# A change to a kernel

A Trainium2 kernel in raw Bass. Each change is traced through the code before it is run; then its result is given, and at the end why.

## The inputs

From the reference program:

~~~python
D_MODEL = 1024
BATCH = 1
SEQ = 512
DEPTH = 2
N_MIXERS = 4
EXPAND = 2
D_INNER = EXPAND * D_MODEL
NORM_EPS = 1e-6
ROPE_THETA = 10000.0
Q_BLOCK = 128
A_HEADS = 16
A_HEAD_DIM = D_INNER // A_HEADS
A_IDX_HEADS = 16
A_IDX_DIM = 64
A_TOPK_MAX = 256
A_SPLITS = (A_HEADS * A_HEAD_DIM, A_HEAD_DIM, A_HEAD_DIM, A_IDX_HEADS * A_IDX_DIM, A_IDX_DIM, A_IDX_HEADS, D_INNER)
B_HEADS = 16
B_HEAD_DIM = D_INNER // B_HEADS
B_CONFIGS = ((128, 1), (512, 4), (2048, 16))
C_HEADS = 8
C_QK_DIM = D_MODEL // C_HEADS
C_V_DIM = D_INNER // C_HEADS
C_CHUNK = 128
C_SPLITS = (C_HEADS * C_QK_DIM, C_HEADS * C_QK_DIM, D_INNER, D_INNER)
D_HEADS = 16
D_K_DIM = D_INNER // D_HEADS
D_V_DIM = D_INNER // D_HEADS
D_CHUNK = 64
kernel_name = "hybrid_dsa_dilated_retnet_hgrn2_trunk"
_drawn_inputs = setup_inputs
def setup_inputs(seed: int = 0) -> dict:
    key = jax.random.key(seed)
    ks = jax.random.split(key, 13)
    a_cols = sum(A_SPLITS)
    c_cols = sum(C_SPLITS)
    na, nb_, nc, nd = (_n_layers_of(m) for m in range(N_MIXERS))
    def w(k, shape, fan_in):
        return jax.random.normal(k, shape, jnp.float32) * (fan_in ** -0.5)
    return {
        "x": jax.random.normal(ks[0], (BATCH, SEQ, D_MODEL), jnp.float32),
        "norm_g": 1.0 + 0.02 * jax.random.normal(ks[1], (DEPTH, D_MODEL), jnp.float32),
        "final_g": 1.0 + 0.02 * jax.random.normal(ks[2], (D_MODEL,), jnp.float32),
        "a_w_in": w(ks[3], (na, D_MODEL, a_cols), D_MODEL),
        "a_w_out": w(ks[4], (na, D_INNER, D_MODEL), D_INNER),
        "b_w_in": w(ks[5], (nb_, D_MODEL, 4 * D_INNER), D_MODEL),
        "b_w_out": w(ks[6], (nb_, D_INNER, D_MODEL), D_INNER),
        "c_w_in": w(ks[7], (nc, D_MODEL, c_cols), D_MODEL),
        "c_w_out": w(ks[8], (nc, D_INNER, D_MODEL), D_INNER),
        "d_w_in": w(ks[9], (nd, D_MODEL, 4 * D_INNER), D_MODEL),
        "d_w_out": w(ks[10], (nd, D_INNER, D_MODEL), D_INNER),
        "hgrn_lb_logits": 0.5 * jax.random.normal(ks[11], (DEPTH, D_INNER), jnp.float32),
    }
def setup_inputs(seed=0):
    import zlib
    import numpy as np
    out = dict(_drawn_inputs(seed))
    spreads = {}
    factors = {'norm_g': 4.63, 'final_g': 2.786}
    for name, (base, spread) in spreads.items():
        noise = np.random.default_rng([zlib.crc32(name.encode()), seed]).standard_normal(out[name].shape)
        drawn = base * np.exp(spread * noise) if base else spread * noise
        out[name] = __import__('jax').numpy.asarray(drawn.astype(out[name].dtype))
    for name, factor in factors.items():
        out[name] = (out[name] * factor).astype(out[name].dtype)
    return out
~~~

## The kernel

This version passes the check below. Parts that the changes do not touch are left out, as marked.

~~~python
from contextlib import ExitStack
import numpy as np
import concourse.bass as bass
from concourse import mybir
F32 = mybir.dt.float32
F32R = mybir.dt.float32r
ALU = mybir.AluOpType
ACT = mybir.ActivationFunctionType
P = 128
D_MODEL, SEQ, D_INNER = 1024, 512, 2048
KT = D_MODEL // P
QB = SEQ // P
HEADS, HEAD_DIM = 16, 128
IDX_HEADS, IDX_DIM = 16, 64
IDX_TILES = IDX_HEADS * IDX_DIM // P
TOP_K = min(256, SEQ // 4)
NORM_EPS = 1e-6
SCALE = HEAD_DIM ** -0.5
IDX_SCALE = IDX_HEADS ** -0.5 * IDX_DIM ** -0.5
NEG = -3e38
CONFIGS = ((128, 1), (512, 4), (2048, 16))
OFF = [P * i * (i + 1) // 2 for i in range(QB)]
COLS = P * QB * (QB + 1) // 2
T_OFF = [0, SEQ, SEQ + 3 * P, SEQ + 5 * P]
LATE_GATES = 2
EARLY_GATES = HEADS - LATE_GATES
G_IK = 0
G_IQ = [1, 2, 3, 6, 7, 8, 9, 10]
G_V, G_K = 5, 11
G_Z = [4] + list(range(12, 12 + EARLY_GATES - 2))
G_Q = [G_Z[-1] + 1] + list(range(G_Z[-1] + 3, G_Z[-1] + 2 + HEADS + LATE_GATES))
G_Z += [G_Q[0] + 1] + G_Q[HEADS:]
G_OUT = [G_Q[-1] + 1, 0]
G_B = G_OUT[0] + HEADS
G_OUT[1] = G_B + 4 * HEADS
TILES = G_OUT[1] + HEADS
SLOTS = 3
N_B = G_OUT[0]
PROJECTIONS = N_B + 4 * HEADS
BANK = [n % 2 for n in range(PROJECTIONS)]
BANK[2:6] = [3, 0, 4, 1]
BANK[N_B:] = [(0, 1, 7)[i % 3] for i in range(4 * HEADS)]
TURN = [BANK[:n].count(BANK[n]) for n in range(PROJECTIONS)]
R_IQ, R_K = 1, 1 + IDX_TILES
R_Q = R_K + 1
R_B = R_Q + HEADS
assert TOP_K == P == 8 * HEADS and T_OFF[-1] + P == COLS
ALL = slice(0, SEQ)
CHOOSING = slice(TOP_K, SEQ)
M_ORDER = (0, 1, 2, 3, 4, 6, 7, 5)
POOL_OUT, DVE_OUT = (2, 4, 6), (0, 1, 3, 5, 7)
POOL_SQUARES = 6
HALVES = (slice(0, SEQ // 2), slice(SEQ // 2, SEQ))
SUM_BANKS, SPREAD_BANKS = (0, 2), (1, 3)
S_BANK, T_BANK = 2, 5
FREE_BLOCKS = (2, 3, 4)
BEGUN_BLOCKS = FREE_BLOCKS + (1,)
IQ_STEPS = range(3, IDX_TILES)
VECTOR_HEADS = range(HEADS, 2 * HEADS - 1)
CUT = OFF[3]
PARTS = (((0, 2, 0, 1), (2, 2, 3, 3)), ((1, 2, 2, 2), (3, 1, 7, 1)), ((2, 2, 5, 3),), ((3, 1, 9, 1),))
def turned_before(n):
    by_vector = sum(x in VECTOR_HEADS for x in range(n))
    return n - by_vector, by_vector
def n_of(g):
    return g if g < G_OUT[0] else g - HEADS
def build(nc, xT, x_rows, gains, weights, rope_tables, dilated_bias, causal_bias, ident_in, outT):
    with ExitStack() as ctx:
        def sb(name, shape, dt=F32):
            return ctx.enter_context(nc.sbuf_tensor(name, shape, dt))
        def sem(name):
            return ctx.enter_context(nc.semaphore(name))
        ps = ctx.enter_context(nc.psum_tensor("ps", [P, 8, SEQ], F32))
# ... lines 74 to 132 left out
        w_hi_ready, w_lo_ready, early_lo_ready, tile_done = (
            sem("w_hi_ready"), sem("w_lo_ready"), sem("early_lo_ready"), sem("tile_done"))
# ... lines 135 to 146 left out
        bank_read = {b: sem(f"bank_read{b}") for b in (0, 1, 3, 4, 7)}
# ... lines 148 to 155 left out
        scores_done, scores_read, exp_done, inv_ready, probs_ready = (
            sem("scores_done"), sem("scores_read"), sem("exp_done"), sem("inv_ready"), sem("probs_ready"))
        blocks_turned, turned_hi_ready, turned_lo_ready = (
            sem("blocks_turned"), sem("turned_hi_ready"), sem("turned_lo_ready"))
        probs_turned, pT_hi_ready, pT_lo_ready, o_done, gated_ready = (
            sem("probs_turned"), sem("pT_hi_ready"), sem("pT_lo_ready"), sem("o_done"), sem("gated_ready"))
# ... lines 162 to 164 left out
        def landed(g):
            return 16 * (g // 2 + 1)
        def hi_count(g):
            return g + 2
        def lo_count(g):
            return g - 1
        def wait_for_tile(eng, g):
            if g < 2:
                eng.wait_ge(early_lo_ready, 3 - g)
            else:
                eng.wait_ge(w_lo_ready, lo_count(g))
# ... lines 176 to 178 left out
            def load_tile(g):
                if g >= 2:
                    wait_for_tile(sp, g - 2)
                sp.dma_start(w_raw[:, g % 2, :], weights[g]).then_inc(w_landed[g % 2], 16)
            def load_rows(i):
                sp.dma_start(rows[:, 2 * i:2 * i + 2, :], x_rows[i]).then_inc(rows_landed[i], 16)
# ... lines 185 to 213 left out
        def _(pe):
            def sum_squares():
                pe.wait_ge(squares_added, KT - 1)
                pe.matmul(ps[:, S_BANK, :], ones[:, :], square_sum[:, :], start=True, stop=True).then_inc(sum_done, 1)
            def sum_last_squares(half):
                added = KT if half == 0 else POOL_SQUARES
                pe.wait_ge(residual_ready, 3 * KT + SUM_BANKS[half] + 1)
                for at in range(added, KT + 1):
# ... lines 222 to 227 left out
                    for i in range(half * QB // 2, (half + 1) * QB // 2):
                        last = pe.matmul(ps[:, SUM_BANKS[half], i:i + 1], of[:, i * P:(i + 1) * P], ones[:, 0:1],
                                         start=(at == added and i % 2 == 0), stop=(at == KT and i % 2 == 1))
                last.then_inc(sum_done, 1)
            def spread_last(half):
                pe.wait_ge(diagonal_ready, QB + (half + 1) * QB // 2)
                tokens = HALVES[half]
                pe.wait_ge(residual_ready, 3 * KT + SPREAD_BANKS[half] + 1)
                pe.matmul(ps[:, SPREAD_BANKS[half], tokens], ones[:, :], square_sum[:, tokens], start=True,
                          stop=True).then_inc(spread_done, 1)
            def spread(bank, diagonals):
                pe.wait_ge(diagonal_ready, diagonals)
                pe.matmul(ps[:, bank, :], ones[:, :], square_sum[:, :], start=True, stop=True).then_inc(spread_done, 1)
            def step(g, at, tokens=ALL):
                k = M_ORDER[at]
                blk = slice(k * P, (k + 1) * P)
# ... lines 244 to 247 left out
                if at == KT - 1:
                    last.then_inc(tile_done, 1)
            def project(g, part=range(KT), tokens=ALL, u_after=None):
                n = n_of(g)
                if 0 in part:
                    if TURN[n]:
                        pe.wait_ge(bank_read[BANK[n]], TURN[n])
                    wait_for_tile(pe, g)
                for at in part:
                    if u_after is not None:
                        pe.wait_ge(u_lo_ready, u_after + at + 1)
                    step(g, at, tokens)
            def turn_iw():
                pe.wait_ge(iwT_ready, 1)
                pe.wait_ge(ident_landed, 16)
                for i in range(1, QB):
                    last = pe.transpose(ps[:, T_BANK, (i - 1) * IDX_HEADS:i * IDX_HEADS],
                                        iwT[:, i * P:(i + 1) * P], ident[0:IDX_HEADS, 0:IDX_HEADS])
                last.then_inc(iw_turned, 1)
            def index_scores(t):
                pe.wait_ge(rope_lo_ready, t + R_IQ + 1)
                if t == 0:
                    pe.wait_ge(rstd_ready, 1)
                    pe.wait_ge(iw_ready, 1)
                    pe.wait_ge(bank_read[3], 1)
                    pe.wait_ge(bank_read[4], 1)
                for s, head in enumerate((first_head, second_head)):
                    for kk, i in enumerate((3, 2, 1)):
# ... lines 276 to 279 left out
                        pe.matmul(out, head[:, t % 2, qs], ik[:, 0, ks], start=True, stop=False)
                        pe.matmul(out, head[:, t % 2, qs], ik[:, 1, ks], start=False, stop=True).then_inc(idx_done, 1)
            def turn_v(g):
                n = n_of(g)
                pe.wait_ge(bank_read[BANK[n]], TURN[n] + 1)
                for j in range(QB):
                    last = pe.transpose(ps[:, T_BANK + 1, j * P:(j + 1) * P], v_f[:, j * P:(j + 1) * P], ident[:, :])
                last.then_inc(v_turned, 1)
            def scores(n, slot, r):
                pe.wait_ge(rope_lo_ready, r + 1)
                for kk, i in enumerate((3, 2, 1, 0)):
                    if n:
                        pe.wait_ge(scores_read, n * QB - QB + (1, 2, 4, 4)[kk])
                    at = 2 * P if i == 0 else 0
                    out = ps[:, S_BANK + max(i, 1) - 1, at:at + (i + 1) * P]
                    qs, ks = slice(i * P, (i + 1) * P), slice(0, (i + 1) * P)
                    pe.matmul(out, q_hi[:, slot, qs], k_hi[:, ks], start=True, stop=False)
                    pe.matmul(out, q_hi[:, slot, qs], k_lo[:, ks], start=False, stop=False)
                    last = pe.matmul(out, q_lo[:, slot, qs], k_hi[:, ks], start=False, stop=True)
                    if i != 1:
                        last.then_inc(scores_done, 1)
            def turn_probs(n):
                pe.wait_ge(probs_ready, n * QB + QB)
                if n:
                    pe.wait_ge(gated_ready, n)
                for b, js in enumerate(((0,), (1,), (2, 3))):
                    for j in js:
                        for i in range(j, QB):
                            at = T_OFF[j] - T_OFF[js[0]] + (i - j) * P
                            src = OFF[i] + j * P
                            last = pe.transpose(ps[:, T_BANK + b, at:at + P], probs[:, src:src + P], ident[:, :])
                    last.then_inc(probs_turned, 1)
            def output_by_parts(n):
                pe.wait_ge(gated_ready, n)
                number = turned_before(n)[1]
                for j, parts in enumerate(PARTS):
                    vs = slice(j * P, (j + 1) * P)
                    for i, count, block, step in parts:
                        pe.wait_ge(turned_lo_ready, 2 * number + (1 if block + (count - 1) * step < 6 else 2))
                        out = ps[:, T_BANK, i * P:(i + count) * P]
                        hi, lo = (t[:, :].rearrange("p (b c) -> p b c", c=P)[:, block:block + (count - 1) * step + 1:step, :]
                                  for t in (pT_hi, pT_lo))
                        pe.matmul(out, v_hi[:, vs], hi, start=(j == 0 and i == 0), stop=False)
                        pe.matmul(out, v_hi[:, vs], lo, start=False, stop=False)
                        last = pe.matmul(out, v_lo[:, vs], hi, start=False, stop=(i + count == QB and j == QB - 1))
                last.then_inc(o_done, 1)
            def output(n):
                for j in range(QB):
                    pe.wait_ge(pT_lo_ready, turned_before(n)[0] * 3 + min(j, 2) + 1)
                    out = ps[:, T_BANK, j * P:SEQ]
                    vs, cols = slice(j * P, (j + 1) * P), slice(T_OFF[j], T_OFF[j] + SEQ - j * P)
                    pe.matmul(out, v_hi[:, vs], pT_hi[:, cols], start=(j == 0), stop=False)
                    pe.matmul(out, v_hi[:, vs], pT_lo[:, cols], start=False, stop=False)
                    last = pe.matmul(out, v_lo[:, vs], pT_hi[:, cols], start=False, stop=(j == QB - 1))
                last.then_inc(o_done, 1)
            def out_block(layer, t, m, tokens, first, final):
                g = G_OUT[layer] + t
                blk = slice(m * P, (m + 1) * P)
                out, hi, lo = ps[:, m, tokens], o_his[t % 4], o_los[t % 4]
                pe.matmul(out, w_hi[:, g % SLOTS, blk], hi[:, tokens], start=first, stop=False)
                pe.matmul(out, w_hi[:, g % SLOTS, blk], lo[:, tokens], start=False, stop=False)
                return pe.matmul(out, w_lo[:, g % SLOTS, blk], hi[:, tokens], start=False, stop=final)
            def wait_for_head(layer, t):
                wait_for_tile(pe, G_OUT[layer] + t)
                pe.wait_ge(o_lo_ready, layer * HEADS + t + 1)
            def out_projection(layer, t):
                wait_for_head(layer, t)
                for m in M_ORDER:
                    if layer and t == 0 and m in BEGUN_BLOCKS:
                        continue
                    if t == 0 and m in bank_read:
                        pe.wait_ge(bank_read[m], BANK[0:N_B + layer * 4 * HEADS].count(m))
                    if t == 0 and m == T_BANK:
                        pe.wait_ge(gated_ready, (layer + 1) * HEADS)
                    end = layer == 1 and t == HEADS - 3
                    last = out_block(layer, t, m, ALL, t == 0, end)
                    if end and m != M_ORDER[-1]:
                        last.then_inc(y_done, 1)
                last.then_inc(tile_done, 1)
            def last_out_projections(layer, tokens, ends):
                for at, m in enumerate(M_ORDER):
                    if layer:
                        pe.wait_ge(residual_ready, (2 if ends else 1) * KT + at + 1)
                    last = out_block(layer, HEADS - 2, m, tokens, layer == 1, False)
                    if ends and m == M_ORDER[-1]:
                        last.then_inc(tile_done, 1)
                    last = out_block(layer, HEADS - 1, m, tokens, False, True)
                    if ends and m == M_ORDER[-1]:
                        last.then_inc(tile_done, 1)
                    else:
                        last.then_inc(y_done, 1)
                    if not ends:
                        continue
                    if layer and at == 4:
                        sum_last_squares(0)
            def head_a(hd):
                query, attend, finish = hd < HEADS + LATE_GATES, 2 <= hd < HEADS + 2, 3 <= hd < HEADS + 3
                if attend:
                    scores(hd - 2, hd % 2, R_Q + hd - 2)
                if query:
                    project(G_Q[hd], range(2 if hd == 3 else 0, KT // 2))
                if finish:
                    output(hd - 3)
                end = KT - 2 if hd == HEADS + 1 else KT
                if query:
                    project(G_Q[hd], range(KT // 2, end))
                if hd == 2:
                    project(G_Q[hd + 1], range(0, 2))
                if attend:
                    turn_probs(hd - 2)
                if end < KT:
                    project(G_Q[hd], range(end, KT))
            def first_head_b():
                project(G_B, u_after=KT)
                project(G_B + 1, range(0, 6))
                sum_squares()
                project(G_B + 1, range(6, KT))
                project(G_B + 2)
                project(G_B + 3)
                turn_v(G_B + 2)
            def head_b(hd):
                n, tile = HEADS + hd - 1, G_B + 4 * hd
                scores(n, 0, R_B + 2 * hd - 1)
                for g in range(tile, tile + 3):
                    project(g)
                project(tile + 3, range(0, 2 if hd == HEADS - 1 else KT))
                output_by_parts(n)
                if hd < HEADS - 1:
                    turn_v(tile + 2)
            def last_head():
                n, tile = 2 * HEADS - 1, G_OUT[1]
                scores(n, 0, R_B + 2 * HEADS - 1)
                turn_v(tile - 2)
                project(tile - 1, range(2, KT))
                wait_for_head(1, 0)
                for m in FREE_BLOCKS:
                    out_block(1, 0, m, ALL, True, False)
                pe.wait_ge(v_lo_ready, HEADS + 1)
                pe.wait_ge(bank_read[7], BANK.count(7))
                turn_probs(n)
                pe.wait_ge(bank_read[1], BANK.count(1))
                out_block(1, 0, 1, ALL, True, False)
                output(n)
            pe.wait_ge(ones_ready, 1)
            pe.wait_ge(early_lo_ready, 1)
            for at in range(KT // 2):
                pe.wait_ge(u_lo_ready, at + 1)
                step(G_IK, at)
            wait_for_tile(pe, G_IQ[0])
            for at in range(KT // 2):
                step(G_IQ[0], at, CHOOSING)
            wait_for_tile(pe, G_IK)
            for at in range(KT // 2, KT):
                pe.wait_ge(u_lo_ready, at + 1)
                step(G_IK, at)
                step(G_IQ[0], at, CHOOSING)
            project(G_IQ[1], tokens=CHOOSING)
            turn_iw()
            project(G_IQ[2], range(0, 5), tokens=CHOOSING)
            spread(S_BANK, QB)
            project(G_IQ[2], range(5, KT), tokens=CHOOSING)
            project(G_Z[0])
            project(G_V)
            index_scores(0)
            for t in IQ_STEPS:
# ... lines 445 to 453 left out
            for z in range(3, EARLY_GATES - 1):
                project(G_Z[z])
            pe.wait_ge(v_lo_ready, 1)
            head_a(0)
            project(G_Z[EARLY_GATES - 1])
            for hd in range(1, HEADS + 3):
                head_a(hd)
            for t in range(HEADS - 2):
                out_projection(0, t)
            for t in (HEADS - 2, HEADS - 1):
                wait_for_head(0, t)
            last_out_projections(0, ALL, True)
            pe.wait_ge(residual_ready, 2)
            first_head_b()
            for hd in range(1, HEADS):
                head_b(hd)
            last_head()
            for t in range(HEADS - 2):
                out_projection(1, t)
            for t in (HEADS - 2, HEADS - 1):
                wait_for_head(1, t)
            for half, tokens in enumerate(HALVES):
                last_out_projections(1, tokens, half == 1)
            spread_last(0)
            sum_last_squares(1)
            spread_last(1)
        @block.scalar
        def _(act):
            def split_w(g):
                act.wait_ge(w_landed[g % 2], landed(g))
                if g >= SLOTS:
                    act.wait_ge(tile_done, g - SLOTS + 1)
                act.activation(w_hi[:, g % SLOTS, :], w_raw[:, g % 2, :], ACT.Copy).then_inc(w_hi_ready, 1)
            def split_u(layer, m):
                act.activation(u_hi[:, m, :], h[:, m, :], ACT.Copy,
                               scale=gain[:, layer * KT + m:layer * KT + m + 1]).then_inc(u_hi_ready, 1)
            def norm():
                for at, m in enumerate(M_ORDER):
                    act.wait_ge(residual_ready, at + 1)
                    split_u(1, m)
                    act.activation(square[:, at, :], h[:, m, :], ACT.Square).then_inc(squares_ready, 1)
                    if at == 5:
                        split_w(G_B + 1)
            def last_norm(half):
                tokens = HALVES[half]
                for at, m in enumerate(M_ORDER):
                    act.wait_ge(residual_ready, (2 + half) * KT + at + 1)
                    act.activation(square[:, at, tokens], h[:, m, tokens], ACT.Square).then_inc(squares_ready, 1)
                    if half and at == 5:
                        last_root(0)
                for at in POOL_OUT:
                    m = M_ORDER[at]
                    act.activation(h[:, m, tokens], h[:, m, tokens], ACT.Copy,
                                   scale=gain[:, 2 * KT + m:2 * KT + m + 1]).then_inc(out_half, 1)
            def last_root(half):
                blocks = slice(half * QB // 2, (half + 1) * QB // 2)
                act.wait_ge(sum_done, 2 + half)
                root(root_turned[:, blocks], ps[:, SUM_BANKS[half], blocks])
            def square_rows(i):
                act.wait_ge(rows_landed[i], 16)
                act.activation(rows[:, 2 * i:2 * i + 2, :], rows[:, 2 * i:2 * i + 2, :], ACT.Square,
                               accum_out=row_sums[:, i:i + 1]).then_inc(rows_summed, 1)
            def root(out, sums):
                act.activation(out, sums, ACT.Sqrt, scale=1.0 / D_MODEL, bias=eps[:, 0:1]).then_inc(root_ready, 1)
            def rope_hi(r, out):
                act.wait_ge(rotated_ready, r + 1)
                act.activation(out, rotated[:, r % 2, :], ACT.Copy).then_inc(rope_hi_ready, 1)
# ... lines 521 to 528 left out
            def relu(t):
                for s in range(2):
                    for kk, i in enumerate((3, 2, 1)):
                        act.wait_ge(idx_done, 6 * t + 3 * s + kk + 1)
                        bank = ps[:, (S_BANK, T_BANK)[s] + i - 1, 0:(i + 1) * P]
                        act.activation(bank, bank, ACT.Relu).then_inc(rel_ready, 1)
            def v_part(vn):
                act.wait_ge(v_turned, vn + 1)
                act.activation(v_hi[:, :], ps[:, T_BANK + 1, :], ACT.Copy).then_inc(v_hi_ready, 1)
            def silu(z, row, g):
                n = n_of(g)
                act.wait_ge(bank_read[BANK[n]], TURN[n] + 1)
                act.activation(gated[:, row, :], z_f[:, :], ACT.Silu).then_inc(silu_ready, 1)
            def exps(n):
                by_tensor, by_vector = turned_before(n)
                if by_vector:
                    act.wait_ge(blocks_turned, by_vector)
                elif by_tensor:
                    act.wait_ge(probs_turned, by_tensor * 3)
                for kk, i in enumerate((3, 2, 1, 0)):
                    act.wait_ge(scores_read, n * QB + kk + 1)
                    cols = slice(OFF[i], OFF[i] + (i + 1) * P)
                    act.activation(probs[:, cols], neg_s[:, cols], ACT.Exp, bias=neg_max[:, i:i + 1], scale=-1.0,
                                   accum_out=den[:, i:i + 1]).then_inc(exp_done, 1)
            def probs_hi(n):
                for b, (at, end) in enumerate(((0, T_OFF[1]), (T_OFF[1], T_OFF[2]), (T_OFF[2], COLS))):
                    act.wait_ge(probs_turned, turned_before(n)[0] * 3 + b + 1)
                    act.activation(pT_hi[:, at:end], ps[:, T_BANK + b, 0:end - at],
                                   ACT.Copy).then_inc(pT_hi_ready, 1)
            def turned_hi(n):
                act.wait_ge(blocks_turned, turned_before(n)[1] + 1)
                act.wait_ge(o_done, n)
                for part in (slice(0, CUT), slice(CUT, COLS)):
                    act.activation(pT_hi[:, part], turned[:, part], ACT.Copy).then_inc(turned_hi_ready, 1)
            def split_o(layer, t):
                act.wait_ge(gated_ready, layer * HEADS + t + 1)
                act.wait_ge(tile_done, G_OUT[layer] + (t - 2 if t < 4 else t - 3))
                act.activation(o_his[t % 4], gated[:, t, :], ACT.Copy).then_inc(o_hi_ready, 1)
            def head_a(hd):
                attend, rope = 2 <= hd < HEADS + 2, 1 <= hd < HEADS + 1
                if 0 < hd < HEADS + LATE_GATES:
                    split_w(G_Q[hd] + 2)
                if attend:
                    exps(hd - 2)
                if rope:
                    rope_hi(R_Q + hd - 1, q_hi[:, (hd - 1) % 2, :])
                if hd > HEADS:
                    z = hd - LATE_GATES - 1
                    silu(z, z, G_Z[z])
                if attend:
                    probs_hi(hd - 2)
            def head_b(hd):
                n, tile, r = HEADS + hd - 1, G_B + 4 * hd, R_B + 2 * hd
                if hd:
                    exps(n)
                    split_w(tile + 2)
                    split_w(tile + 3)
                    turned_hi(n)
                rope_hi(r, q_hi[:, 0, :])
                split_w(tile + 4)
                rope_hi(r + 1, k_hi[:, :])
                split_w(tile + 5)
                if hd < HEADS - 1:
                    silu(n + 1, hd, tile + 3)
                    act.preload_act_table(ACT.Exp)
                    v_part(hd + 1)
                else:
                    exps(n + 1)
                    v_part(hd + 1)
                    split_o(1, 0)
                    silu(n + 1, hd, tile + 3)
                    probs_hi(n + 1)
            def out_projections(layer):
                for t in range(HEADS):
                    if t < HEADS - 2:
                        split_o(layer, t + 2)
                    if t == HEADS - 3:
                        act.preload_act_table(ACT.Sqrt)
                    if G_OUT[layer] + t + 2 < TILES and t < HEADS - 1:
                        split_w(G_OUT[layer] + t + 2)
            act.dma_start(h[:, 0, :], xT[0:P, :]).then_inc(x_landed[0], 16)
            act.dma_start(gain[:, :], gains).then_inc(gain_landed, 16)
            act.preload_act_table(ACT.Sqrt)
            half = D_MODEL // 2
            act.wait_ge(first_half_landed, 16)
            act.activation(w_hi[:, 0, 0:half], w_raw[:, 0, 0:half], ACT.Copy).then_inc(w_hi_ready, 1)
            act.wait_ge(gain_landed, 16)
            for m in (0, 1, 2, 3):
                act.wait_ge(x_landed[m], 16)
# ... lines 618 to 667 left out
            act.preload_act_table(ACT.Exp)
            for hd in range(2, HEADS + 2):
                head_a(hd)
            split_o(0, 0)
            head_a(HEADS + 2)
            split_o(0, 1)
            out_projections(0)
            norm()
            split_w(G_B + 2)
            split_w(G_B + 3)
            act.wait_ge(sum_done, 1)
            root(rstd[:, :], ps[:, S_BANK, :])
            act.preload_act_table(ACT.Exp)
            for hd in range(HEADS):
                head_b(hd)
            split_o(1, 1)
            out_projections(1)
            last_norm(0)
            last_norm(1)
            last_root(1)
            for half in range(2):
                for at in POOL_OUT:
                    m, tokens = M_ORDER[at], HALVES[half]
                    act.wait_ge(out_pool, half * len(POOL_OUT) + POOL_OUT.index(at) + 1)
                    act.dma_start(outT[m * P:(m + 1) * P, tokens], h[:, m, tokens]).then_inc(out_stored, 16)
        @block.vector
        def _(dve):
            def norm():
                for at, m in enumerate(M_ORDER):
                    if at < KT - 1:
                        dve.wait_ge(y_done, at + 1)
                    else:
                        dve.wait_ge(tile_done, G_OUT[0] + HEADS)
                    dve.tensor_tensor(h[:, m, :], ps[:, m, :], h[:, m, :], ALU.add).then_inc(residual_ready, 1)
                    if at:
                        dve.wait_ge(u_hi_ready, KT + at)
                        u_part(1, at - 1)
                dve.wait_ge(u_hi_ready, 2 * KT)
                u_part(1, KT - 1)
            def last_residual(half, at):
# ... lines 708 to 712 left out
                else:
                    dve.wait_ge(tile_done, G_OUT[1] + HEADS)
                dve.tensor_tensor(h[:, m, tokens], ps[:, m, tokens], h[:, m, tokens],
                                  ALU.add).then_inc(residual_ready, 1)
# ... lines 717 to 723 left out
            def last_copy(half):
                dve.wait_ge(spread_done, 2 + half)
                dve.tensor_copy(rstd[:, HALVES[half]], ps[:, SPREAD_BANKS[half], HALVES[half]]).then_inc(rstd_ready, 1)
            def last_scale(half, at):
                m, tokens = M_ORDER[at], HALVES[half]
                dve.scalar_tensor_tensor(out=h[:, m, tokens], in0=h[:, m, tokens],
                                         scalar=gain[:, 2 * KT + m:2 * KT + m + 1], in1=ps[:, SPREAD_BANKS[half], tokens],
                                         op0=ALU.mult, op1=ALU.mult).then_inc(out_dve, 1)
            def u_part(layer, at):
                m = M_ORDER[at]
                dve.scalar_tensor_tensor(out=u_lo[:, m, :], in0=h[:, m, :],
                                         scalar=gain[:, layer * KT + m:layer * KT + m + 1],
                                         in1=u_hi[:, m, :].bitcast(F32), op0=ALU.mult,
                                         op1=ALU.subtract).then_inc(u_lo_ready, 1)
            def split_early(g, part, count):
                dve.wait_ge(w_hi_ready, count)
                dve.tensor_tensor(w_lo[:, g, part], w_raw[:, g, part], w_hi[:, g, part].bitcast(F32),
                                  ALU.subtract).then_inc(early_lo_ready, 1)
            def inverse_of_rows(done):
                dve.wait_ge(root_ready, done)
                dve.reciprocal(inv_turned[:, :], root_turned[:, :]).then_inc(inv_turned_ready, 1)
            def diagonal(blocks):
                for i in blocks:
                    dve.tensor_scalar(square_sum[:, i * P:(i + 1) * P], ident[:, :], inv_turned[:, i:i + 1], None,
                                      ALU.mult).then_inc(diagonal_ready, 1)
            def scale_tables():
                for s in range(2):
                    dve.tensor_tensor(scaled[:, s, :], table[:, s, :], rstd[:, :], ALU.mult).then_inc(tables_scaled, 1)
            def scale_values(g):
                n = n_of(g)
                dve.wait_ge(tile_done, g + 1)
                dve.tensor_tensor(v_f[:, :], ps[:, BANK[n], :], rstd[:, :], ALU.mult).then_inc(bank_read[BANK[n]], 1)
            def scale_gate(z, g):
                n = n_of(g)
                dve.wait_ge(tile_done, g + 1)
                if z:
                    dve.wait_ge(silu_ready, z)
                dve.tensor_tensor(z_f[:, :], ps[:, BANK[n], :], rstd[:, :], ALU.mult).then_inc(bank_read[BANK[n]], 1)
            def first_rope():
                n, half = n_of(G_B), P // 2
                dve.wait_ge(tile_done, G_B + 1)
                dve.tensor_tensor(by_sin[0:half, :], ps[half:P, BANK[n], :], table[half:P, 1, :], ALU.mult)
                dve.tensor_tensor(by_sin[half:P, :], ps[0:half, BANK[n], :], table[0:half, 1, :], ALU.mult)
                dve.tensor_tensor(by_cos[:, :], ps[:, BANK[n], :], table[:, 0, :], ALU.mult).then_inc(
                    bank_read[BANK[n]], 1)
                dve.wait_ge(bank_read[BANK[n]], TURN[n] + 1)
                dve.tensor_tensor(rotated[:, 0, :], by_cos[:, :], by_sin[:, :], ALU.add).then_inc(first_ready, 1)
            def scale_first(rows_of, done):
                dve.wait_ge(first_ready, done)
                dve.tensor_tensor(rotated[rows_of, 0, :], rotated[rows_of, 0, :], rstd[rows_of, :],
                                  ALU.mult).then_inc(rotated_ready, 1)
            def rope(r, g):
                n, half = n_of(g), P // 2
                dve.wait_ge(tile_done, g + 1)
                dve.wait_ge(rotated_ready, r)
                for out, other in ((slice(0, half), slice(half, P)), (slice(half, P), slice(0, half))):
                    dve.tensor_tensor(by_sin[out, :], ps[other, BANK[n], :], scaled[other, 1, :], ALU.mult)
                dve.tensor_tensor(by_cos[:, :], ps[:, BANK[n], :], scaled[:, 0, :], ALU.mult).then_inc(
                    bank_read[BANK[n]], 1)
                dve.wait_ge(bank_read[BANK[n]], TURN[n] + 1)
                dve.wait_ge(rope_lo_ready, r - 1)
                dve.tensor_tensor(rotated[:, r % 2, :], by_cos[:, :], by_sin[:, :],
                                  ALU.add).then_inc(rotated_ready, 1)
            def index_products(g, tokens, parts):
# ... lines 788 to 793 left out
                dve.tensor_tensor(by_cos[rows_of, tokens], ps[rows_of, BANK[n], tokens], table[rows_of, 2, tokens],
                                  ALU.mult).then_inc(bank_read[BANK[n]], 1)
                dve.wait_ge(bank_read[BANK[n]], TURN[n] + 1)
            def index_rope(t):
                r = R_IQ + t
                dve.wait_ge(tile_done, G_IQ[t] + 1)
                dve.wait_ge(rotated_ready, r)
                index_products(G_IQ[t], CHOOSING, 4)
# ... lines 802 to 825 left out
            def mask_scores(n, bias, offset):
                for kk, i in enumerate((3, 2, 1, 0)):
                    if i:
                        if n:
                            dve.wait_ge(exp_done, n * QB + kk + 1 - QB)
                        dve.wait_ge(scores_done, n * 3 + kk + 1)
                    elif n:
                        dve.wait_ge(exp_done, n * QB)
                    at = 2 * P if i == 0 else 0
                    width = (i + 1) * P
                    dve.tensor_tensor_reduce(neg_s[:, OFF[i]:OFF[i] + width],
                                             ps[:, S_BANK + max(i, 1) - 1, at:at + width],
                                             bias[:, offset(i):offset(i) + width], -SCALE, -NEG, ALU.add, ALU.min,
                                             neg_max[:, i:i + 1]).then_inc(scores_read, 1)
            def invert(n):
                dve.wait_ge(exp_done, n * QB + QB)
                dve.reciprocal(inv_den[:, :], den[:, :]).then_inc(inv_ready, 1)
            def turn_blocks(n):
                number = turned_before(n)[1]
                dve.wait_ge(probs_ready, n * QB + QB)
                if number:
                    dve.wait_ge(turned_hi_ready, 2 * number)
                    dve.wait_ge(turned_lo_ready, 2 * number)
                source, target = (t[:, :].rearrange("p (b c) -> p b c", c=P) for t in (probs, turned))
                for rows_at in range(0, P, 32):
                    for cols_at in range(0, P, 32):
                        last = dve.transpose(target[cols_at:cols_at + 32, :, rows_at:rows_at + 32],
                                             source[rows_at:rows_at + 32, :, cols_at:cols_at + 32])
                last.then_inc(blocks_turned, 1)
            def probs_lo(n):
                for b, (at, end) in enumerate(((0, T_OFF[1]), (T_OFF[1], T_OFF[2]), (T_OFF[2], COLS))):
                    dve.wait_ge(pT_hi_ready, turned_before(n)[0] * 3 + b + 1)
                    dve.tensor_tensor(pT_lo[:, at:end], ps[:, T_BANK + b, 0:end - at],
                                      pT_hi[:, at:end].bitcast(F32), ALU.subtract).then_inc(pT_lo_ready, 1)
            def v_part(vn):
                dve.wait_ge(v_hi_ready, vn + 1)
                dve.tensor_tensor(v_lo[:, :], ps[:, T_BANK + 1, :], v_hi[:, :].bitcast(F32),
                                  ALU.subtract).then_inc(v_lo_ready, 1)
            def gate(n, row):
                dve.wait_ge(o_done, n + 1)
                dve.wait_ge(silu_ready, n + 1)
                dve.tensor_tensor(gated[:, row, :], ps[:, T_BANK, :], gated[:, row, :],
                                  ALU.mult).then_inc(gated_ready, 1)
            def split_o(layer, t):
                dve.wait_ge(o_hi_ready, layer * HEADS + t + 1)
                dve.tensor_tensor(o_los[t % 4], gated[:, t, :], o_his[t % 4].bitcast(F32),
                                  ALU.subtract).then_inc(o_lo_ready, 1)
            def head_a(hd):
                attend, roped, finish = 2 <= hd < HEADS + 2, 1 <= hd < HEADS + 1, 3 <= hd < HEADS + 3
                if attend:
                    mask_scores(hd - 2, bias_a, lambda i: OFF[i])
                if roped:
                    rope(R_Q + hd - 1, G_Q[hd - 1])
                if attend:
                    invert(hd - 2)
                if hd > HEADS:
                    z = hd - LATE_GATES - 1
                    scale_gate(z, G_Z[z])
                if finish:
                    gate(hd - 3, hd - 3)
                if attend:
                    probs_lo(hd - 2)
            def head_b(hd):
                n, tile, r = HEADS + hd - 1, G_B + 4 * hd, R_B + 2 * hd
                if hd:
                    mask_scores(n, bias_b, lambda i: SEQ - (i + 1) * P)
                    invert(n)
                    turn_blocks(n)
                    rope(r, tile)
                rope(r + 1, tile + 1)
                scale_values(tile + 2)
                if hd < HEADS - 1:
                    scale_gate(n + 1, tile + 3)
                    if hd:
                        gate(n, hd - 1)
                    v_part(hd + 1)
                else:
                    gate(n, hd - 1)
                    mask_scores(n + 1, bias_b, lambda i: SEQ - (i + 1) * P)
                    invert(n + 1)
                    v_part(hd + 1)
                    split_o(1, 0)
                    scale_gate(n + 1, tile + 3)
                    probs_lo(n + 1)
                    gate(n + 1, hd)
            dve.memset(ones[:, :], 1.0).then_inc(ones_ready, 1)
            dve.memset(eps[:, :], NORM_EPS).then_inc(eps_ready, 1)
            half = D_MODEL // 2
            split_early(0, slice(0, half), 1)
            dve.wait_ge(gain_landed, 16)
            for at in range(KT // 2):
                dve.wait_ge(u_hi_ready, at + 1)
                u_part(0, at)
            split_early(1, slice(0, D_MODEL), 2)
            split_early(0, slice(half, D_MODEL), 3)
            for at in range(KT // 2, KT):
                dve.wait_ge(u_hi_ready, at + 1)
                u_part(0, at)
            dve.wait_ge(tile_done, 1)
            dve.tensor_copy(iwT, ps[64:64 + IDX_HEADS, BANK[0], :]).then_inc(iwT_ready, 1)
            dve.wait_ge(key_table_landed, 16)
            index_products(G_IK, ALL, 2)
# ... lines 928 to 943 left out
            for i in range(1, QB):
                last = dve.tensor_scalar(iw[:, i - 1, :], ps[:, T_BANK, (i - 1) * IDX_HEADS:i * IDX_HEADS],
                                         inv_turned[:, i:i + 1], IDX_SCALE, ALU.mult, ALU.mult)
            last.then_inc(iw_ready, 1)
            index_rope(1)
            scale_gate(0, G_Z[0])
# ... lines 950 to 988 left out
            for hd in range(2, HEADS + 2):
                head_a(hd)
            split_o(0, 0)
            head_a(HEADS + 2)
            for t in range(1, HEADS):
                split_o(0, t)
            norm()
            first_rope()
            dve.wait_ge(root_ready, 2)
            dve.reciprocal(rstd[:, :], rstd[:, :]).then_inc(rstd_ready, 1)
            dve.wait_ge(rstd_ready, 2)
            scale_first(ALL_ROWS, 2)
            scale_tables()
            dve.wait_ge(tables_scaled, 4)
            for hd in range(HEADS):
                head_b(hd)
            for t in range(1, HEADS):
                split_o(1, t)
            for at, m in enumerate(M_ORDER):
                if at < KT - 1:
                    dve.wait_ge(y_done, KT - 1 + at + 1)
                else:
                    dve.wait_ge(tile_done, G_OUT[1] + HEADS - 2)
                dve.tensor_tensor(h[:, m, :], ps[:, m, :], h[:, m, :], ALU.add).then_inc(residual_ready, 1)
            for at in range(KT):
                last_residual(0, at)
            for at in range(KT - 1):
                last_residual(1, at)
            last_inverse(0)
            last_residual(1, KT - 1)
            last_copy(0)
            for at in DVE_OUT[:2]:
# ... lines 1021 to 1028 left out
        def _(pool):
            def split_w(g, moved=0):
                if moved:
                    pool.wait_ge(rope_lo_ready, moved)
                pool.wait_ge(w_hi_ready, hi_count(g))
                pool.tensor_tensor(w_lo[:, g % SLOTS, :], w_raw[:, g % 2, :], w_hi[:, g % SLOTS, :].bitcast(F32),
                                   ALU.subtract).then_inc(w_lo_ready, 1)
# ... lines 1036 to 1054 left out
            def rope_lo(r, hi, lo):
                pool.wait_ge(rope_hi_ready, r + 1)
                pool.tensor_tensor(lo, rotated[:, r % 2, :], hi.bitcast(F32), ALU.subtract).then_inc(rope_lo_ready, 1)
# ... lines 1058 to 1066 left out
            def normalise(n):
                pool.wait_ge(inv_ready, n + 1)
                for i in (3, 2, 1, 0):
                    cols = slice(OFF[i], OFF[i] + (i + 1) * P)
                    pool.tensor_scalar(probs[:, cols], probs[:, cols], inv_den[:, i:i + 1], 1.0, ALU.mult,
                                       ALU.mult).then_inc(probs_ready, 1)
# ... lines 1073 to 1079 left out
            def head_a(hd):
                attend, rope = 2 <= hd < HEADS + 2, 1 <= hd < HEADS + 1
                if 0 < hd < HEADS + LATE_GATES:
                    split_w(G_Q[hd] + 2)
                if attend:
                    normalise(hd - 2)
                if rope:
                    slot = (hd - 1) % 2
                    rope_lo(R_Q + hd - 1, q_hi[:, slot, :], q_lo[:, slot, :])
            def head_b(hd):
                n, tile, r = HEADS + hd - 1, G_B + 4 * hd, R_B + 2 * hd
                if hd:
                    normalise(n)
                    split_w(tile + 2)
                    split_w(tile + 3)
                    turned_lo(n)
                rope_lo(r, q_hi[:, 0, :], q_lo[:, 0, :])
                split_w(tile + 4)
                rope_lo(r + 1, k_hi[:, :], k_lo[:, :])
                split_w(tile + 5)
                if hd == HEADS - 1:
                    normalise(n + 1)
            def out_projections(layer):
                for t in range(HEADS):
                    if G_OUT[layer] + t + 2 < TILES and t < HEADS - 1:
                        split_w(G_OUT[layer] + t + 2)
            pool.memset(score[:, :], 0.0).then_inc(score_zeroed, 1)
            pool.wait_ge(score_zeroed, 1)
            split_w(2)
            split_w(3)
            split_w(4)
            split_w(5)
            low = slice(0, P // 2)
            pool.wait_ge(rope_hi_ready, 1)
            pool.wait_ge(w_lo_ready, lo_count(5))
            pool.tensor_tensor(ik[low, 1, :], rotated[low, 0, :], ik[low, 0, :].bitcast(F32),
                               ALU.subtract).then_inc(ik_lo_ready, 1)
            pool.wait_ge(ik_lo_ready, 1)
            pool.tensor_tensor(ik[P // 2:P, 1, :], rotated[low, 0, :], ik[low, 0, :].bitcast(F32),
# ... lines 1119 to 1123 left out
            for i in range(1, QB):
                last = pool.tensor_copy(score[:, OFF[i] - P + i * P:OFF[i] + i * P], bias_a[:, 0:P])
            last.then_inc(score_zeroed, 1)
            split_w(G_Z[0] + SLOTS)
            index_lo(1, G_Z[0] + SLOTS)
# ... lines 1129 to 1157 left out
ALL_ROWS = slice(0, P)
def rotary_table(rows_per_head, sin):
    dim = 2 * rows_per_head
    freqs = np.float32(10000.0) ** (-np.arange(0, dim, 2, dtype=np.float32) / np.float32(dim))
    angle = np.arange(SEQ, dtype=np.float32)[None, :] * freqs[np.arange(P) % rows_per_head][:, None]
    if not sin:
        return np.cos(angle)
    return np.sin(angle) * np.where(np.arange(P) // rows_per_head % 2 == 0, 1, -1).astype(np.float32)[:, None]
# ... lines 1166 to 1174 left out
def tiles_of(w):
    n = w.shape[1] // P
    return w.reshape(KT, P, n, P).transpose(2, 1, 0, 3).reshape(n, P, D_MODEL)
def kernel(**inputs):
# ... lines 1179 to 1203 left out
    args = [nc.dram_tensor(name, a.shape, mybir.dt.from_np(a.dtype), kind="ExternalInput").ap()
            for name, a in arrays.items()]
    args.append(nc.dram_tensor("outT", (D_MODEL, SEQ), F32, kind="ExternalOutput").ap())
# ... lines 1207 to 1210 left out
~~~

## The check

Each version is built for the chip and then run in the instruction-level simulator with its race detector on. The run must end, and the outputs must be finite and agree with the reference within bounds. A version can fail by a data race, a semaphore race, a deadlock, NaN or inf, wrong values, a read of memory that it has not written, or a refusal by the build. The simulator fills memory that was never written with NaN and refuses most reads of bytes that still belong to an earlier tile.

## Change 1, to the kernel above

~~~diff
--- before.py
+++ after.py
@@ -53,8 +53,8 @@
 HALVES = (slice(0, SEQ // 2), slice(SEQ // 2, SEQ))
 SUM_BANKS, SPREAD_BANKS = (0, 2), (1, 3)
 S_BANK, T_BANK = 2, 5
-FREE_BLOCKS = (2, 3, 4)
-BEGUN_BLOCKS = FREE_BLOCKS + (1,)
+SCORE_BLOCKS, FREE_BLOCKS = (2, 3, 4), (1, 0)
+BEGUN = 3
 IQ_STEPS = range(3, IDX_TILES)
 VECTOR_HEADS = range(HEADS, 2 * HEADS - 1)
 CUT = OFF[3]
@@ -345,12 +345,10 @@
             def out_projection(layer, t):
                 wait_for_head(layer, t)
                 for m in M_ORDER:
-                    if layer and t == 0 and m in BEGUN_BLOCKS:
-                        continue
                     if t == 0 and m in bank_read:
-                        pe.wait_ge(bank_read[m], BANK[0:N_B + layer * 4 * HEADS].count(m))
+                        pe.wait_ge(bank_read[m], BANK[0:N_B].count(m))
                     if t == 0 and m == T_BANK:
-                        pe.wait_ge(gated_ready, (layer + 1) * HEADS)
+                        pe.wait_ge(gated_ready, HEADS)
                     end = layer == 1 and t == HEADS - 3
                     last = out_block(layer, t, m, ALL, t == 0, end)
                     if end and m != M_ORDER[-1]:
@@ -400,26 +398,40 @@
             def head_b(hd):
                 n, tile = HEADS + hd - 1, G_B + 4 * hd
                 scores(n, 0, R_B + 2 * hd - 1)
-                for g in range(tile, tile + 3):
+                for g in range(tile, tile + 4):
                     project(g)
-                project(tile + 3, range(0, 2 if hd == HEADS - 1 else KT))
                 output_by_parts(n)
                 if hd < HEADS - 1:
                     turn_v(tile + 2)
+            def begin_blocks(t, blocks):
+                wait_for_head(1, t)
+                for m in blocks:
+                    out_block(1, t, m, ALL, t == 0, False)
             def last_head():
                 n, tile = 2 * HEADS - 1, G_OUT[1]
                 scores(n, 0, R_B + 2 * HEADS - 1)
                 turn_v(tile - 2)
-                project(tile - 1, range(2, KT))
-                wait_for_head(1, 0)
                 for m in FREE_BLOCKS:
-                    out_block(1, 0, m, ALL, True, False)
+                    pe.wait_ge(bank_read[m], BANK.count(m))
+                begin_blocks(0, FREE_BLOCKS)
+                begin_blocks(1, FREE_BLOCKS)
+                pe.wait_ge(scores_read, 2 * HEADS * QB)
+                begin_blocks(0, SCORE_BLOCKS)
+                begin_blocks(1, SCORE_BLOCKS)
                 pe.wait_ge(v_lo_ready, HEADS + 1)
                 pe.wait_ge(bank_read[7], BANK.count(7))
                 turn_probs(n)
-                pe.wait_ge(bank_read[1], BANK.count(1))
-                out_block(1, 0, 1, ALL, True, False)
+                begin_blocks(2, FREE_BLOCKS)
                 output(n)
+                for t in range(2):
+                    begin_blocks(t, (6, 7))
+                pe.wait_ge(gated_ready, 2 * HEADS)
+                for t in range(2):
+                    out_block(1, t, T_BANK, ALL, t == 0, False).then_inc(tile_done, 1)
+                for m in M_ORDER:
+                    if m not in FREE_BLOCKS:
+                        last = out_block(1, 2, m, ALL, False, False)
+                last.then_inc(tile_done, 1)
             pe.wait_ge(ones_ready, 1)
             pe.wait_ge(early_lo_ready, 1)
             for at in range(KT // 2):
@@ -468,7 +480,7 @@
             for hd in range(1, HEADS):
                 head_b(hd)
             last_head()
-            for t in range(HEADS - 2):
+            for t in range(BEGUN, HEADS - 2):
                 out_projection(1, t)
             for t in (HEADS - 2, HEADS - 1):
                 wait_for_head(1, t)
@@ -562,7 +574,10 @@
                     act.activation(pT_hi[:, part], turned[:, part], ACT.Copy).then_inc(turned_hi_ready, 1)
             def split_o(layer, t):
                 act.wait_ge(gated_ready, layer * HEADS + t + 1)
-                act.wait_ge(tile_done, G_OUT[layer] + (t - 2 if t < 4 else t - 3))
+                if layer and t == 2:
+                    act.wait_ge(scores_done, 2 * HEADS * 3)
+                else:
+                    act.wait_ge(tile_done, G_OUT[layer] + (t - 2 if t < 4 else t - 3))
                 act.activation(o_his[t % 4], gated[:, t, :], ACT.Copy).then_inc(o_hi_ready, 1)
             def head_a(hd):
                 attend, rope = 2 <= hd < HEADS + 2, 1 <= hd < HEADS + 1
@@ -581,6 +596,9 @@
                 n, tile, r = HEADS + hd - 1, G_B + 4 * hd, R_B + 2 * hd
                 if hd:
                     exps(n)
+                    if hd == HEADS - 1:
+                        split_o(1, 0)
+                        split_o(1, 1)
                     split_w(tile + 2)
                     split_w(tile + 3)
                     turned_hi(n)
@@ -593,13 +611,14 @@
                     act.preload_act_table(ACT.Exp)
                     v_part(hd + 1)
                 else:
+                    split_w(tile + 6)
                     exps(n + 1)
                     v_part(hd + 1)
-                    split_o(1, 0)
+                    split_o(1, 2)
                     silu(n + 1, hd, tile + 3)
                     probs_hi(n + 1)
             def out_projections(layer):
-                for t in range(HEADS):
+                for t in range(layer, HEADS):
                     if t < HEADS - 2:
                         split_o(layer, t + 2)
                     if t == HEADS - 3:
@@ -680,7 +699,6 @@
             act.preload_act_table(ACT.Exp)
             for hd in range(HEADS):
                 head_b(hd)
-            split_o(1, 1)
             out_projections(1)
             last_norm(0)
             last_norm(1)
@@ -890,6 +908,9 @@
                 if hd:
                     mask_scores(n, bias_b, lambda i: SEQ - (i + 1) * P)
                     invert(n)
+                    if hd == HEADS - 1:
+                        split_o(1, 0)
+                        split_o(1, 1)
                     turn_blocks(n)
                     rope(r, tile)
                 rope(r + 1, tile + 1)
@@ -900,12 +921,12 @@
                         gate(n, hd - 1)
                     v_part(hd + 1)
                 else:
+                    scale_gate(n + 1, tile + 3)
                     gate(n, hd - 1)
                     mask_scores(n + 1, bias_b, lambda i: SEQ - (i + 1) * P)
                     invert(n + 1)
                     v_part(hd + 1)
-                    split_o(1, 0)
-                    scale_gate(n + 1, tile + 3)
+                    split_o(1, 2)
                     probs_lo(n + 1)
                     gate(n + 1, hd)
             dve.memset(ones[:, :], 1.0).then_inc(ones_ready, 1)
@@ -1002,7 +1023,7 @@
             dve.wait_ge(tables_scaled, 4)
             for hd in range(HEADS):
                 head_b(hd)
-            for t in range(1, HEADS):
+            for t in range(BEGUN, HEADS):
                 split_o(1, t)
             for at, m in enumerate(M_ORDER):
                 if at < KT - 1:
@@ -1098,9 +1119,10 @@
                 rope_lo(r + 1, k_hi[:, :], k_lo[:, :])
                 split_w(tile + 5)
                 if hd == HEADS - 1:
+                    split_w(tile + 6)
                     normalise(n + 1)
             def out_projections(layer):
-                for t in range(HEADS):
+                for t in range(layer, HEADS):
                     if G_OUT[layer] + t + 2 < TILES and t < HEADS - 1:
                         split_w(G_OUT[layer] + t + 2)
             pool.memset(score[:, :], 0.0).then_inc(score_zeroed, 1)
~~~

### Trace

1. Hunks in order:
- Constants: `SCORE_BLOCKS = (2, 3, 4)`, `FREE_BLOCKS = (1, 0)`, `BEGUN = 3` replace the old block lists.
- PE `out_projection`: the skip for begun blocks goes; the bank waits are now layer-0 counts.
- PE `head_b`: all four tiles are projected whole, also at hd = 15. `begin_blocks` is new. `last_head` starts out tiles 0, 1 and 2 over PSUM banks 0 to 7, with three `tile_done` increments.
- PE main: layer-1 `out_projection` starts at t = 3.
- ACT `split_o`: for layer 1, t = 2 the wait becomes `scores_done` >= 96.
- ACT `head_b`, hd = 15: `split_o(1, 0)` and `split_o(1, 1)` move in after `exps(n)`, before `split_w(tile + 2)`. `split_w(tile + 6)` and `split_o(1, 2)` are added later.
- ACT `out_projections` starts at `layer`; the trailing `split_o(1, 1)` goes.
- DVE `head_b`: `split_o(1, 0)` and `(1, 1)` come after `invert(n)`; `scale_gate` moves up; `split_o(1, 2)` follows `v_part`. The later loop starts at 3.
- Pool: `split_w(tile + 6)` is added before `normalise(n + 1)`; its `out_projections` starts at `layer`.

2. Tile numbers. `EARLY_GATES` = 14, so `G_Z` begins 4, 12..23. `G_Q` is 24, 26..42 and `G_OUT[0]` = 43. `G_B` = 59, `G_OUT[1]` = 59 + 64 = 123, `TILES` = 139. At hd = 15, `tile = G_B + 4 * hd` = 119, so the projections are tiles 119..122 and the output tiles begin at 123.

3. Meaning of `tile_done`. `step` increments it at `at == KT - 1` (`last.then_inc(tile_done, 1)`), once per projected tile. Consumers wait `g + 1`, as in `scale_values`. Each layer-0 output tile adds one, the last two inside `last_out_projections`; `norm` confirms the total with `G_OUT[0] + HEADS` = 59. After tile g the count is therefore g + 1.

4. PE at hd = 15. `project(119)`, `(120)`, `(121)`, `(122)` use banks `(0, 1, 7)[i % 3]` for i = 60..63: 0, 1, 7, 0. `project(122)` waits for bank 0 to be read, which `rope(r, tile)` of tile 119 does on DVE. Projecting 122 whole adds no new bank wait, because the old partial call also contained part 0.

5. Weight splits available on entry to hd = 15. ACT `head_b(14)` has tile = 115 and splits 117, 118, 119 and 120. Tiles 119 and 120 thus exist for PE. Tile 121 is split only by `split_w(tile + 2)` of hd = 15, on ACT, followed by Pool's `split_w(121)`, which waits `hi_count(121)` = 123. The hi count has one extra, from tile 0 being split in two halves, so 123 includes the split of tile 121 itself.

6. New ACT order at hd = 15: `exps(30)`, `split_o(1, 0)`, `split_o(1, 1)`, `split_w(121)`, `split_w(122)`, `turned_hi(30)`. Does `split_o(1, 0)` pass? It waits `gated_ready` >= 17, and the first B head is gated in DVE `head_b(1)`. It then waits `tile_done` >= 123 + (0 - 2) = 121, which is tile 120 finished. PE can reach that: `wait_for_tile(120)` is met by the split from hd = 14, and bank 1 last held tile 117 (i = 58), read by `scale_values` in DVE `head_b(14)`. This one passes.

7. Does `split_o(1, 1)` pass? `gated_ready` >= 18 is met by the gate in DVE `head_b(2)`. The other wait is `act.wait_ge(tile_done, G_OUT[layer] + (t - 2 if t < 4 else t - 3))` = 123 - 1 = 122. The changed branch covers only t == 2, so t = 1 still takes this line. Count 122 means that tile 121 has been projected.

8. Who can supply count 122? Only `project(121)`, which calls `wait_for_tile(pe, 121)`, that is `w_lo_ready` >= `lo_count(121)` = 120. Pool's `split_w(121)` supplies that after `w_hi_ready` >= 123. That count needs ACT's `split_w(121)`, which stands after `split_o(1, 1)` on the same ACT stream. The Trainium skill's overview gives each engine its own instruction stream and program counter, so a wait placed ahead of `split_w(121)` holds it.

9. Could the count arrive another way? The new `.then_inc(tile_done, 1)` lines are in `last_head`, later on PE than `project(121)`. Every other increment belongs to a lower tile or to later tiles. Symbolically, the wait is `G_B + 63` and tile `G_B + 62` is `tile + 2`, so the conflict does not depend on the arithmetic of step 2. The cycle is ACT wait, PE tile 121, Pool low split, ACT high split.

10. The other engines follow. DVE `split_o(1, 1)` waits `o_hi_ready` >= 18, which ACT never posts, so `turn_blocks(30)` and `rope(r, 119)` stop too. Pool finishes `normalise(30)` and stops in `split_w(121)`. No engine is left to break the cycle. In the old order ACT's `split_o(1, 0)` and `(1, 1)` came after the splits of 121 and 122, so the same wait values were satisfiable there.

11. The rest, briefly. `split_w(tile + 6)` is tile 125 and waits `tile_done` >= 123, met by whole `project(122)`, which now precedes it on PE without needing it. Slots: 125 % 3 = 2, last held by tile 122, so the count matches. ACT and Pool then resume at t = 1 with tile 126, so no tile is split twice or skipped. The o splits run 0, 1, 2 and then 3 onward on both ACT and DVE.

12. PSUM in `last_head`: `pe.wait_ge(bank_read[m], BANK.count(m))` covers banks 1 and 0. `scores_read` >= 128 covers banks 2, 3 and 4 after the last mask read. Does `turn_probs(31)` overlap the begun blocks? It writes banks 5, 6 and 7, and `begin_blocks(t, (6, 7))` comes after `output(31)`, which waits for all of `pT_lo_ready`, posted after DVE's reads of those banks. Bank 5 waits for `gated_ready` >= 32. These orders hold on paper.

13. Accumulation: for t = 0 each block begins with `first` true in its own bank, and t = 1 and 2 continue with false. Banks 0 and 1 get t = 2 early; the final loop supplies t = 2 for the other six. Three `tile_done` increments bring 123 to 126, the base expected by `out_projection(1, 3)`.

14. Aliasing of `o_his` and `o_los` is in omitted lines. Whether the earlier write by `split_o(1, 0)` touches a buffer still in use cannot be told from the printed code, and the verdict does not rest on it. The bodies of `step` and `turned_lo` are partly hidden too, but the increment of step 3 and the call order used above are printed.

15. Weighing: the printed code holds one fault, certain on every schedule: ACT waits for tile 121's completion before issuing the weight split that tile 121 needs. It is met at hd = 15, before any of the new `last_head` accesses can run. The forecast is a deadlock.

Verdict before the run: it deadlocks (chance of passing: 2 in 100).

### Result

The version deadlocked.

~~~text
DeadlockException: Deadlock detected!
simulate(): machine quiescent with 44 timeline(s) still parked — deadlock:
  core 0 I-315: parked on SemWait { wait: SyncWait { sync_type: semaphore, id: 122, ant_name: Some("w_lo_ready"), wait_mode: sem_ge_imm, wait_value: Some(120), wait_reg: None }, receive_overhead_ns: 0 }
  core 0 I-5098: parked on SemWait { wait: SyncWait { sync_type: semaphore, id: 122, ant_name: Some("w_lo_ready"), wait_mode: sem_ge_imm, wait_value: Some(120), wait_reg: None }, receive_overhead_ns: 29 }
~~~

## Trying a fix

Step 8 found this cycle. The two waits shown, of 44 parked, want `w_lo_ready` >= 120, which is `lo_count(121)`. With its wait value kept, ACT's `split_o(1, 1)` must follow the split of tile 121 yet precede `turned_hi(n)`, since DVE runs `turn_blocks(n)` after its own `split_o(1, 1)`.

~~~diff
--- before.py
+++ after.py
@@ -599,7 +599,8 @@
                     if hd == HEADS - 1:
                         split_o(1, 0)
-                        split_o(1, 1)
                     split_w(tile + 2)
                     split_w(tile + 3)
+                    if hd == HEADS - 1:
+                        split_o(1, 1)
                     turned_hi(n)
                 rope_hi(r, q_hi[:, 0, :])
~~~

ACT now issues the splits of tiles 121 and 122 first, so Pool and PE can bring `tile_done` to 122. For the banks of tiles 119 to 121 PE needs no DVE work of hd = 15, since they were read in hd = 14. The order of the o splits and every wait value stay. The remaining risk is the hidden storage of `o_his` and `o_los`: an early write could meet a buffer in use. A pass is more likely than not. Chance of passing: 77 in 100.

The patched version passed the check.

The pass confirms that the cycle was the fault met and shows no second fault in the simulator; the patched version was not run on a chip. The patch cures it, with every wait value kept. ACT's `turned_hi(30)` and DVE's `turn_blocks(30)` still stand behind `split_o(1, 1)`, and so behind tile 121. That order comes from change 1 and not from the patch; the passing kernel did not have it. Directly after `split_w(tile + 2)` is another place, not tried.

## Why change 1 failed

The deciding rule, from the code and the skill's overview: each engine runs its own stream, so a wait cannot depend on work queued behind it. In the passing kernel `split_o(1, 0)` and `split_o(1, 1)` followed the weight splits of 121 and 122 on ACT, so the same count could be met. A chip would hang too (not run).

The trace in hindsight. Steps 7 and 8 decided it, and both hold. The recounts hold too: tiles 119 to 122, `hi_count(121)` = 123, slot 125 % 3 = 2, `scores_read` 128, and `tile_done` 126 after three begun tiles. The patched version's pass settles, for the simulator, the orders of steps 11 to 13. Step 14 left the aliasing of `o_his` and `o_los` open because those lines are left out; the pass shows only that the simulator found no conflict with the wait values kept.

To carry over. When a wait is moved earlier on one engine, recount its value and check that no work needed to reach it, here the weight split of the tile being counted, now stands behind it on that engine.
